# A change to a kernel

A Trainium2 kernel in Tile. Each change is traced through the code before it is run; then its result is given, and at the end why.

## The inputs

From the reference program:

~~~python
D_MODEL = 1024
BATCH = 1
SEQ = 2048
DEPTH = 2
GRID_W = 64
CTX_LEN = 256
D_CHUNK = D_MODEL // 4
D_ATTN = D_MODEL // 2
D_LRU = D_MODEL // 4
D_MIX = D_CHUNK + D_ATTN + D_LRU
CHUNK = 128
A_GROUPS = 4
A_GDIM = D_CHUNK // A_GROUPS
HEAD_DIM = 64
N_HEADS = D_ATTN // HEAD_DIM
N_KV_HEADS = N_HEADS // 4
GQA_GROUP = N_HEADS // N_KV_HEADS
D_KV = N_KV_HEADS * HEAD_DIM
Q_BLOCK = 128
ROPE_THETA = 10000.0
LRU_BLOCKS = 4
LRU_BDIM = D_LRU // LRU_BLOCKS
CONV_W = 4
LRU_C = 8.0
N_DIR = 2
IN_SPLITS = (D_CHUNK, D_CHUNK, D_CHUNK,
             D_ATTN, D_KV, D_KV, D_ATTN,
             D_LRU, D_LRU)
IN_OFFSETS = tuple(int(s) for s in np.cumsum(IN_SPLITS)[:-1])
D_IN = int(sum(IN_SPLITS))
ALPHA = (2.0 * DEPTH) ** 0.25
BETA = (8.0 * DEPTH) ** -0.25
LN_EPS = 1e-6
RMS_EPS = 1e-6
kernel_name = "hybrid_parallel_groups_dit_block"
_first_inputs = setup_inputs
_narrow_inputs = setup_inputs
~~~

The reference program's inputs, by name, type and shape:

~~~text
x: float32 [1, 2048, 1024]
c: float32 [1, 1024]
ctx: float32 [1, 256, 1024]
c_ctx: float32 [1024]
w_ada: float32 [2, 1024, 3072]
b_ada: float32 [2, 3072]
w_in: float32 [2, 1024, 2560]
a_norm_g: float32 [2, 256]
a_norm_b: float32 [2, 256]
a_ws: float32 [2, 4, 128, 128]
a_bs: float32 [2, 4, 128]
q_norm_g: float32 [2, 64]
k_norm_g: float32 [2, 64]
conv_w: float32 [2, 4, 256]
conv_b: float32 [2, 256]
lru_wr: float32 [2, 2, 4, 64, 64]
lru_br: float32 [2, 2, 256]
lru_wi: float32 [2, 2, 4, 64, 64]
lru_bi: float32 [2, 2, 256]
lru_lam: float32 [2, 2, 256]
w_o: float32 [2, 1024, 1024]
ln_g: float32 [2, 1024]
ln_b: float32 [2, 1024]
~~~

## The kernel

This version passes the check below. Parts that the changes do not touch are left out, as marked.

~~~python
import math
from contextlib import ExitStack
import concourse.bass as bass
import concourse.tile as tile
from concourse import mybir
from concourse._compat import with_exitstack
F32 = mybir.dt.float32
F16 = mybir.dt.float16
BF16 = mybir.dt.bfloat16
I32 = mybir.dt.int32
AF = mybir.ActivationFunctionType
OP = mybir.AluOpType
AX = mybir.AxisListType.X
PSUM = bass.MemoryType.PSUM
DRAM = bass.MemoryType.DRAM
D = 1024
KC = 8
SEQ = 2048
CTX = 256
TB = 256
NB = 1 + SEQ // TB
# ... lines 22 to 27 left out
def rows_bcast(src, n, parts=128):
    return bass.AP(tensor=src.tensor, offset=src.offset, ap=[[0, parts], [1, n]])
@with_exitstack
def tile_hybrid_groups(
    ctx: ExitStack, tc: tile.TileContext,
    x, c, ctxt, c_ctx, w_ada, b_ada, w_in, a_norm_g, a_norm_b, a_ws, a_bs,
    q_norm_g, k_norm_g, conv_w, conv_b, lru_wr, lru_br, lru_wi, lru_bi, lru_lam,
    w_o, ln_g, ln_b, rope, out,
):
    nc = tc.nc
    DEPTH = w_in.shape[0]
    V, S, G, T = nc.vector, nc.scalar, nc.gpsimd, nc.tensor
# ... lines 40 to 53 stand in the diff
    x1_d = dr.tile([SEQ, D], F32, name="x1_d")
    c1_d = dr.tile([CTX, D], F32, name="c1_d")
    KK = cst.tile([128, 2, NKT, 128], F16, name="KK")
# ... lines 57 to 101 stand in the diff
        wh = pool.tile([128, KC, w], F16, name=f"wh_{g}")
        wl = pool.tile([128, KC, w], F16, name=f"wl_{g}")
        Wt[l][g] = (wh, wl)
        for k in range(KC):
            wf = stage()
            nc.sync.dma_start(wf, w_in[l, k * 128:(k + 1) * 128, c0:c0 + w])
            if k % 2:
                S.activation(wh[:, k], wf, AF.Copy, scale=WS)
            else:
                G.tensor_scalar(wh[:, k], wf, WS, 1.0, op0=OP.mult, op1=OP.mult)
            V.scalar_tensor_tensor(wl[:, k], wf, WS, wh[:, k], op0=OP.mult, op1=OP.subtract)
            yield
    Wt = [{} for _ in range(DEPTH)]
    def pump(gens, n):
        while n and gens:
            try:
                next(gens[0])
                n -= 1
            except StopIteration:
                gens.pop(0)
    def layer(l):
        last = l == DEPTH - 1
        x_src = x[0] if l == 0 else x1_d
        c_src = ctxt[0] if l == 0 else c1_d
        x_dst = out[0] if last else x1_d
# ... lines 127 to 132 stand in the diff
        lp = lctx.enter_context(tc.tile_pool(name=f"lp{l}", bufs=1))
        hbl = [None, None]
        hbc = lp.tile([128, 2], F32, name="hbc")
        def z_phase():
            st = ExitStack()
# ... lines 138 to 215 stand in the diff
                cnt[0] += 1
                return zp.tile([128, 512], F32, name="wf", tag=t, bufs=2 if t in ("gt1", "lra", "sag") else 1)
            order = ["cc", "ag", "kv", "uv", "bg"]
            def ada_gate():
                for h in range(2):
                    ps = pp.tile([2, 512], F32, name="gtp", tag="zps", bufs=4)
                    c0 = 2 * D + h * 512
                    for k in range(KC):
                        w = zp.tile([128, 512], F32, name="wga", tag="xm", bufs=2)
                        nc.sync.dma_start(w, w_ada[l, k * 128:(k + 1) * 128, c0:c0 + 512])
                        yield
                        T.matmul(ps, vcs[:, k], w, start=(k == 0), stop=(k == KC - 1))
                    bt = zp.tile([2, 512], F32, name="gbt", tag="sbg")
# ... lines 229 to 238 stand in the diff
                n = TB
                rx = rxb[b]
                xr = zp.tile([128, 2, n], F32, name="xr", tag="xr")
                for cc in range(2):
                    V.tensor_scalar(xr[:, cc], rx[:, cc, 0:n], pc[:, 12 + cc:13 + cc], pc[:, 20 + cc:21 + cc],
# ... lines 244 to 254 left out
                for d in range(2):
                    gt = []
# ... lines 257 to 273 left out
                    th = zp.tile([128, 2, n], F32, name="th", tag="th")
                    S.activation(th, r, AF.Tanh)
                    a = zp.tile([128, 2, n], F32, name="lra", tag="lra", bufs=2)
                    S.activation(a, r, AF.Exp, scale=-1.0)
                    S.activation(r, a, AF.Square)
                    V.scalar_tensor_tensor(th, r, 1.0, th, op0=OP.add, op1=OP.mult)
                    S.activation(th, th, AF.Sqrt)
                    G.tensor_tensor(ig, ig, xr, op=OP.mult)
# ... lines 282 to 288 stand in the diff
                                                 0.0 if b == 0 else hfl[cc], op0=OP.mult, op1=OP.add)
                            hfl[cc] = hc[:, cc:cc + 1]
                        V.tensor_copy(hc, h[:, :, n - 1])
                        if full(b):
# ... lines 293 to 307 left out
            xT = {}
            side = []
            def start(g):
                if next(g, 0) is None:
                    side.append(g)
# ... lines 313 to 315 left out
                        side.remove(g)
            def prep(b):
                ci = 0 if b else 1
# ... lines 319 to 339 stand in the diff
                                     scale=adaT[l][1][:, k, ci:ci + 1])
                    ks = slice(2 * k2, 2 * k2 + 2)
                    G.tensor_scalar(xh[:, ks], xm, 1.0, 1.0, op0=OP.mult, op1=OP.mult)
                    V.tensor_tensor(xl[:, ks], xm, xh[:, ks], op=OP.subtract)
                xT[b] = (xh, xl)
            def nat(xT_b, t, g, c0=0):
                xh, xl = xT_b
# ... lines 347 to 349 left out
                ts = slice(t * 128, (t + 1) * 128)
# ... lines 351 to 355 left out
            def gmlp(b, uv, sag):
# ... lines 357 to 363 left out
                for t in range(2):
                    V.tensor_scalar(uv[:, t, 256:512], uv[:, t, 256:512], mv[:, t, 0:1], rv[:, t:t + 1],
                                    op0=OP.subtract, op1=OP.mult)
# ... lines 367 to 375 stand in the diff
                    yield
                ga = pp.tile([128, 4, 2, 64], F32, name="ga", tag="zps", bufs=4)
                for g in range(4):
                    gs = slice(g * 64, (g + 1) * 64)
                    T.matmul(ga[:, g], wsh[:, g], vh[:, :, gs], start=True, stop=False)
                    T.matmul(ga[:, g], wsh[:, g], vl[:, :, gs], start=False, stop=False)
                    T.matmul(ga[:, g], wsl[:, g], vh[:, :, gs], start=False, stop=True)
                for g in range(4):
                    gs = slice(g * 64, (g + 1) * 64)
                    V.scalar_tensor_tensor(sag[:, :, gs], ga[:, g], bs[:, g:g + 1], sag[:, :, gs],
                                           op0=OP.add, op1=OP.mult)
                yield
                yield
                yt = pp.tile([128, 2, n], F32, name="yt", tag="tr", bufs=2)
# ... lines 390 to 396 stand in the diff
            def heads(b, qk, ss):
                h0 = 0 if full(b) else 8
                nh = 10 - h0
# ... lines 400 to 407 left out
                for t in range(2):
# ... lines 409 to 411 left out
                    t1 = zp.tile([128, 10, 64], F32, name="t1", tag="t1")
# ... lines 413 to 416 left out
                    else:
                        rp = zp.tile([128, 2, 64], F32, name="rp", tag="rp")
                        r0 = (b - 1) * TB + t * 128
# ... lines 420 to 425 left out
                        t2 = zp.tile([128, 10, 64], F32, name="t2", tag="t2")
# ... lines 427 to 448 left out
                for t in range(2):
                    yield
                    kt = 2 * b + t
                    ts = slice(t * 128, (t + 1) * 128)
# ... lines 453 to 464 left out
                if full(b):
                    nc.sync.dma_start(QSd[b], QS)
            def block(b, bi):
                xh, xl = xTb = xT.pop(b)
                if bi + 1 < NB:
# ... lines 470 to 476 stand in the diff
                    cs = slice(cc * 128, (cc + 1) * 128)
                    for k in range(KC):
                        T.matmul(ps, wh[:, k, cs], xh[:, k], start=(k == 0), stop=False)
                        T.matmul(ps, wh[:, k, cs], xl[:, k], start=False, stop=False)
                        T.matmul(ps, wl[:, k, cs], xh[:, k], start=False, stop=(k == KC - 1))
# ... lines 482 to 485 left out
                    if cc == 1:
                        if b <= 1:
                            V.memset(rx[:, :, 0:2], 0.0)
                        else:
                            V.tensor_copy(rx[:, :, 0:2], rxb[b - 1][:, :, n:n + 2])
# ... lines 491 to 497 stand in the diff
                    if cc % 2:
                        tick()
                if full(b):
                    nc.sync.dma_start(LRd[b][1], sg)
                qk = [zp.tile([128, 10, 64], F32, name=f"qk{t}", tag="qk", bufs=2) for t in range(2)]
                ss = zp.tile([128, 2, 10], F32, name="ss", tag="ss")
                if full(b):
                    sag = zp.tile([128, 2, 256], F32, name="sag", tag="sag", bufs=2)
# ... lines 506 to 513 left out
                for t in range(2):
                    kt = 2 * b + t
                    c0 = 0 if full(b) else 256
# ... lines 517 to 528 left out
                if full(b):
# ... lines 530 to 535 left out
                    for t in range(2):
                        sbg = zp.tile([128, 512], F32, name="sbg", tag="sbg")
                        ps = nat(xTb, t, "bg")
                        S.activation(sbg, ps, AF.Silu, scale=IW)
                        nc.sync.dma_start(SBd[b][:, t], sbg)
# ... lines 541 to 547 stand in the diff
                    block(b, bi)
                    while bi + 1 < NB and border[bi + 1] not in xT:
                        tick()
# ... lines 551 to 560 stand in the diff
                        nc.sync.dma_start(lr[:, 0:3], LRd[b][0:3, :, cc].rearrange("a p t -> p a t"))
                        hb = lr[:, 2]
                    else:
                        nc.sync.dma_start(lr, LRd[b][:, :, cc].rearrange("a p t -> p a t"))
                        hb = p.tile([128, TB], F32, name="hb", tag=f"hb{cc}", bufs=2)
                        V.tensor_tensor_scan(hb[:, ::-1], lr[:, 2, ::-1], lr[:, 3, ::-1], hbl[cc],
                                             op0=OP.mult, op1=OP.add)
# ... lines 568 to 582 stand in the diff
            def wo_prep():
                for k in range(KC):
                    wf = p.tile([128, D], F32, name="wof", tag="xw", bufs=2)
                    nc.sync.dma_start(wf, w_o[l, k * 128:(k + 1) * 128])
                    yield
                    S.activation(OH[:, k], wf, AF.Copy, scale=WS)
                    V.scalar_tensor_tensor(OL[:, k], wf, WS, OH[:, k], op0=OP.mult, op1=OP.subtract)
                    yield
# ... lines 591 to 604 left out
            blk, sbs, yas = {}, {}, {}
            def load(b):
                QS = p.tile([128, 8, TB], F16, name="aQS", tag="aQS", bufs=2)
                nc.sync.dma_start(QS, QSd[b])
                QB = p.tile([65, 8, TB], F16, name="aQB", tag="aQB", bufs=2)
# ... lines 610 to 612 left out
                sb = p.tile([128, 2, 512], F32, name="asb", tag="asb", bufs=2)
                nc.sync.dma_start(sb, SBd[b])
                sbs[b] = sb
# ... lines 616 to 622 stand in the diff
                    load(b)
                QS, QB = blk[b]
                kv = h // 4
                nk = CTX + SEQ if b else CTX
                mz = MZ[u % 3]
                for t in range(2):
                    pm = p.tile([128, 5], F32, name="pm", tag="pm", bufs=4)
                    i = 0
                    for k0 in range(0, nk, 512):
                        w = min(512, nk - k0)
                        ps = pp.tile([128, 512], F32, name="sps", tag="sps", bufs=3)
# ... lines 634 to 637 left out
                        if i < 5 or t == 0:
                            yield
                    V.tensor_reduce(mz[:, t, 64:65], pm[:, :i], axis=AX, op=OP.max, negate=True)
                for _ in range(5):
                    yield
                mp = pp.tile([65, TB], F32, name="mp", tag="sps", bufs=3)
# ... lines 644 to 696 stand in the diff
                b, h = units[u]
                QS, QB = blk[b]
                kv = h // 4
# ... lines 700 to 714 left out
            def attend(u, j):
# ... lines 716 to 722 left out
                for i in range(2):
                    kt = 2 * j + i
                    for t in range(2):
                        ts = slice(t * 128, (t + 1) * 128)
# ... lines 727 to 744 left out
                for t in range(2):
                    hs = slice(h * 64, (h + 1) * 64)
                    V.scalar_tensor_tensor(yB[:, t, hs], ol[:, t], rc[:, t:t + 1], sb[:, t, hs],
                                           op0=OP.mult, op1=OP.mult)
                if h == 7:
                    wos.append(wo(b))
            def wo(b):
# ... lines 752 to 764 stand in the diff
                            T.transpose(ps[:, i, t * 128:(t + 1) * 128], yB[:, t, cc * 128:(cc + 1) * 128], idF)
                    cs = slice(2 * c2, 2 * c2 + 2)
                    S.activation(yt[:, 0, cs], ps, AF.Copy, scale=ysc(b))
                    V.scalar_tensor_tensor(yt[:, 1, cs], ps, ysc(b), yt[:, 0, cs], op0=OP.mult, op1=OP.subtract)
                    yield
                    yield
                def chunk(hl, k, ts):
                    if k < 2:
# ... lines 773 to 779 stand in the diff
                    nc.scalar.dma_start(xt, src[ts])
                    r = p.tile([128, D], F32, name="r", tag="r", bufs=2)
# ... lines 782 to 788 stand in the diff
                            T.matmul(ps, chunk(1, k, ts), OH[:, k, ns], start=False, stop=(k == 5))
                            if k != 5:
                                yield
                        V.tensor_tensor(r[:, ns], ps, gB[:, ci, ns], op=OP.mult)
                        V.scalar_tensor_tensor(r[:, ns], xt[:, ns], ALPHA, r[:, ns], op0=OP.mult, op1=OP.add)
# ... lines 794 to 801 left out
                    V.tensor_scalar(nm, mv[:, 0:1], rv, -1.0, op0=OP.mult, op1=OP.mult)
                    S.activation(r, r, AF.Identity, bias=nm, scale=rv)
                    G.tensor_tensor(r, r, lng, op=OP.mult)
                    G.tensor_tensor(r, r, lnb, op=OP.add)
# ... lines 806 to 811 stand in the diff
            mx = [maxp(u) for u in range(len(units))]
            def upto(u):
                while len(units) - len(mx) <= u and mx:
                    try:
                        next(mx[0])
                    except StopIteration:
                        mx.pop(0)
            fill = []
# ... lines 820 to 826 stand in the diff
                        yield
                rights.close()
                for a in prep:
                    yield
# ... lines 831 to 837 stand in the diff
                                                                        tag="xw", bufs=2)):
# ... lines 839 to 844 stand in the diff
                for s in range(len(steps) + LAG):
                    if s < len(steps):
# ... lines 847 to 850 left out
                        if len(units) - len(mx) < u + LOOK:
                            due += 16.0 / 9
                            n = int(due)
                            due -= n
                            pump(mx, n)
# ... lines 856 to 872 stand in the diff
_INS = ['x', 'c', 'ctx', 'c_ctx', 'w_ada', 'b_ada', 'w_in', 'a_norm_g', 'a_norm_b', 'a_ws', 'a_bs',
        'q_norm_g', 'k_norm_g', 'conv_w', 'conv_b', 'lru_wr', 'lru_br', 'lru_wi', 'lru_bi', 'lru_lam',
        'w_o', 'ln_g', 'ln_b']
_OUTS = [((1, 2048, 1024), 'float32')]
def rope_table(n=SEQ, grid_w=64, theta=10000.0, nf=16):
# ... lines 878 to 881 left out
    for half, idx in enumerate((pos // grid_w, pos % grid_w)):
        ang = idx.astype(np.float32)[:, None] * inv
# ... lines 884 to 887 left out
def kernel(**inputs):
# ... lines 889 to 895 left out
    for name in _INS + ["rope"]:
        a = rope_table() if name == "rope" else _np.ascontiguousarray(inputs[name])
        arrays[f"in_{name}_dram"] = a
        args.append(nc.dram_tensor(f"in_{name}_dram", a.shape, _mybir.dt.from_np(a.dtype), kind="ExternalInput").ap())
    for i, (shape, dtype) in enumerate(_OUTS):
        dt = _mybir.dt.from_np(_np.dtype(dtype))
        args.append(nc.dram_tensor(f"out_{i}_dram", shape, dt, kind="ExternalOutput").ap())
# ... lines 903 to 906 left out
~~~

## The check

Each version is built for the chip and then run in the instruction-level simulator with its race detector on. The run must end, and the outputs must be finite and agree with the reference within bounds. A version can fail by a data race, a semaphore race, a deadlock, NaN or inf, wrong values, a read of memory that it has not written, or a refusal by the build. The simulator fills memory that was never written with NaN and refuses most reads of bytes that still belong to an earlier tile. Tile gives a tile its slot at its first write; tiles of one tag take their slots in the order in which the code first writes them, while other ready work may be reordered; a deadlock over slots is found when the kernel is built.

## Change 1, to the kernel above

~~~diff
--- before.py
+++ after.py
@@ -40,14 +40,8 @@
     cst = ctx.enter_context(tc.tile_pool(name="cst", bufs=1))
     dr = ctx.enter_context(tc.tile_pool(name="dr", bufs=1, space=DRAM))
     idF = cst.tile([128, 128], F32, name="idF")
-    with tc.tile_pool(name="io", bufs=1) as p:
-        iot = p.tile([128, 128], I32, name="iot")
-        G.iota(iot, pattern=[[1, 128]], base=0, channel_multiplier=-1)
-        V.tensor_scalar(idF, iot, 0.0, None, op0=OP.is_equal)
     idH = cst.tile([128, 128], F16, name="idH")
-    V.tensor_copy(idH, idF)
     nhalf = cst.tile([128, 32], F32, name="nhalf")
-    V.memset(nhalf, -0.5)
     vcs = cst.tile([128, KC, 2], F32, name="vcs")
     adaT = [[cst.tile([128, KC, 2], F32, name=f"adaT{l}{j}") for j in range(2)] for l in range(DEPTH)]
     gate_d = [dr.tile([2, D], F32, name=f"gate_d{l}") for l in range(DEPTH)]
@@ -57,45 +51,53 @@
     KB = cst.tile([65, 2, NKT, 128], F16, name="KB")
     VX = cst.tile([128, NKT, 2, 130], F16, name="VX")
     MZ = [cst.tile([128, 2, 65], F16, name=f"MZ{i}") for i in range(3)]
-    V.memset(KB[64:65], 1.0)
-    V.memset(VX[:, :, :, 128:129], 1.0)
-    for m in MZ:
-        V.memset(m, 0.0)
     def rsq(pool, dst, src, scale, eps, n):
         t = pool.tile([128, n], F32, name="rsq_t", tag=f"rsq{n}", bufs=2)
         G.tensor_scalar(t, src, scale, eps, op0=OP.mult, op1=OP.add)
         G.tensor_tensor(dst, t, nhalf[:, :n], op=OP.pow)
-    with tc.tile_pool(name="c0", bufs=1) as p, tc.tile_pool(name="c0p", bufs=1, space=PSUM) as pp:
-        craw = p.tile([16, 128], F32, name="craw")
-        nc.sync.dma_start(craw[0:8], c.rearrange("o (k p) -> (o k) p", p=128))
-        nc.sync.dma_start(craw[8:16], c_ctx.rearrange("(k p) -> k p", p=128))
-        S.activation(craw, craw, AF.Silu)
-        cps = pp.tile([128, 2, KC], F32, name="cps")
-        T.transpose(cps.rearrange("p i k -> p (i k)"), craw, idF[:16, :16])
-        V.tensor_copy(vcs, cps.rearrange("p i k -> p k i"))
-    def ada(l, js):
-        with tc.tile_pool(name=f"ada{l}_{js[0]}", bufs=1, reuse_waits="tile") as p, \
-                tc.tile_pool(name=f"adap{l}_{js[0]}", bufs=1, space=PSUM, reuse_waits="tile") as pp:
-            for j in js:
-                acc = pp.tile([2, 2, 512], F32, name="acc", tag="acc", bufs=2)
+    def consts_late():
+        V.memset(nhalf, -0.5)
+        V.tensor_copy(idH, idF)
+        V.memset(VX[:, :, :, 128:129], 1.0)
+        for m in MZ:
+            V.memset(m, 0.0)
+        G.memset(KB[64:65], 1.0)
+    def ada_start():
+        with tc.tile_pool(name="c0", bufs=1) as p, tc.tile_pool(name="c0p", bufs=1, space=PSUM) as pp:
+            craw = p.tile([16, 128], F32, name="craw")
+            nc.scalar.dma_start(craw[0:8], c.rearrange("o (k p) -> (o k) p", p=128))
+            nc.scalar.dma_start(craw[8:16], c_ctx.rearrange("(k p) -> k p", p=128))
+            ws = []
+            for j in range(2):
                 for k in range(KC):
-                    w = p.tile([128, 2, 512], F32, name="wada", tag="wada", bufs=4)
-                    nc.sync.dma_start(w, w_ada[l, k * 128:(k + 1) * 128, j * D:(j + 1) * D]
+                    w = p.tile([128, 2, 512], F32, name=f"wada{j}{k}")
+                    nc.sync.dma_start(w, w_ada[0, k * 128:(k + 1) * 128, j * D:(j + 1) * D]
                                       .rearrange("p (a b) -> p a b", b=512))
+                    ws.append(w)
+            bts = []
+            for j in range(2):
+                bt = p.tile([2, D], F32, name=f"bt{j}")
+                nc.scalar.dma_start(bt, rows_bcast(b_ada[0, j * D:(j + 1) * D], D, 2))
+                bts.append(bt)
+            iot = p.tile([128, 128], I32, name="iot")
+            G.iota(iot, pattern=[[1, 128]], base=0, channel_multiplier=-1)
+            V.tensor_scalar(idF, iot, 0.0, None, op0=OP.is_equal)
+            S.activation(craw, craw, AF.Silu)
+            cps = pp.tile([128, 2, KC], F32, name="cps")
+            T.transpose(cps.rearrange("p i k -> p (i k)"), craw, idF[:16, :16])
+            V.tensor_copy(vcs, cps.rearrange("p i k -> p k i"))
+            for j in range(2):
+                acc = pp.tile([2, 2, 512], F32, name=f"acc{j}")
+                for k in range(KC):
                     for n in range(2):
-                        T.matmul(acc[:, n], vcs[:, k], w[:, n], start=(k == 0), stop=(k == KC - 1))
-                bt = p.tile([2, D], F32, name="bt", tag="bt", bufs=2)
-                nc.scalar.dma_start(bt, rows_bcast(b_ada[l, j * D:(j + 1) * D], D, 2))
-                row = p.tile([2, D], F32, name="row", tag="row", bufs=2)
-                V.scalar_tensor_tensor(row, acc.rearrange("p a b -> p (a b)"), 1.0 if j == 1 else 0.0,
-                                       bt, op0=OP.add, op1=OP.add)
-                if j == 2:
-                    nc.sync.dma_start(gate_d[l], row)
-                else:
-                    tp = pp.tile([128, KC, 2], F32, name="tp", tag="tp", bufs=2)
-                    for k in range(KC):
-                        T.transpose(tp[:, k], row[:, k * 128:(k + 1) * 128], idF[:2, :2])
-                    V.tensor_copy(adaT[l][j], tp)
+                        T.matmul(acc[:, n], vcs[:, k], ws[j * KC + k][:, n], start=(k == 0), stop=(k == KC - 1))
+                row = p.tile([2, D], F32, name=f"row{j}")
+                V.scalar_tensor_tensor(row, acc.rearrange("p a b -> p (a b)"), float(j), bts[j],
+                                       op0=OP.add, op1=OP.add)
+                tp = pp.tile([128, KC, 2], F32, name=f"tp{j}")
+                for k in range(KC):
+                    T.transpose(tp[:, k], row[:, k * 128:(k + 1) * 128], idF[:2, :2])
+                V.tensor_copy(adaT[0][j], tp)
     GRP = {"uv": (0, 512), "ag": (512, 512), "kv": (1024, 512), "bg": (1536, 512), "cc": (2048, 512)}
     def load_w(l, g, pool, stage):
         c0, w = GRP[g]
@@ -127,6 +129,7 @@
         QSd = [dr.tile([128, 8, TB], F16, name=f"QSd{l}_{b}") for b in range(NB)]
         SBd = [dr.tile([128, 2, 512], F32, name=f"SBd{l}_{b}") for b in range(NB)]
         YAd = [dr.tile([128, 2, 2, TB], F16, name=f"YAd{l}_{b}") for b in range(NB)]
+        YCd = [dr.tile([128, 2, 2, TB], F16, name=f"YCd{l}_{b}") for b in range(NB)]
         LRd = [dr.tile([4, 128, 2, TB], F32, name=f"LRd{l}_{b}") for b in range(NB)]
         full = lambda b: b > 0 or not last
         ysc = lambda b: 2.0 ** -4 if b else 2.0 ** -8
@@ -138,78 +141,7 @@
             wp = st.enter_context(tc.tile_pool(name=f"zw{l}", bufs=1, reuse_waits="tile"))
             zp = st.enter_context(tc.tile_pool(name=f"zp{l}", bufs=1, reuse_waits="tile"))
             pp = st.enter_context(tc.tile_pool(name=f"zps{l}", bufs=1, space=PSUM, reuse_waits="tile"))
-            prow = wp.tile([22, 128], F32, name="prow")
-            nc.scalar.dma_start(prow[0:4], lru_lam[l].rearrange("d (a p) -> (d a) p", p=128))
-            nc.scalar.dma_start(prow[4:8], lru_br[l].rearrange("d (a p) -> (d a) p", p=128))
-            nc.scalar.dma_start(prow[8:12], lru_bi[l].rearrange("d (a p) -> (d a) p", p=128))
-            nc.scalar.dma_start(prow[12:20], conv_w[l].rearrange("d (a p) -> (d a) p", p=128))
-            nc.scalar.dma_start(prow[20:22], conv_b[l].rearrange("(a p) -> a p", p=128))
-            tps = pp.tile([128, 512], F32, name="tps", tag="tr", bufs=2)
-            T.transpose(tps[:, 0:22], prow, idF[:22, :22])
-            pc = wp.tile([128, 22], F32, name="pc")
-            V.tensor_copy(pc, tps[:, 0:22])
-            sp = wp.tile([128, 4], F32, name="sp")
-            t0 = wp.tile([128, 4], F32, name="t0")
-            t1 = wp.tile([128, 4], F32, name="t1")
-            t2 = wp.tile([128, 4], F32, name="t2")
-            t3 = wp.tile([128, 4], F32, name="t3")
-            S.activation(t0, pc[:, 0:4], AF.Abs)
-            S.activation(t0, t0, AF.Exp, scale=-1.0)
-            V.tensor_scalar(t1, t0, 2.0, None, op0=OP.add)
-            V.reciprocal(t1, t1)
-            V.tensor_tensor(t1, t1, t0, op=OP.mult)
-            V.tensor_tensor(t2, t1, t1, op=OP.mult)
-            V.memset(t3, 1.0 / 17)
-            for i in range(7, -1, -1):
-                V.tensor_tensor(t3, t3, t2, op=OP.mult)
-                V.tensor_scalar(t3, t3, 1.0 / (2 * i + 1), None, op0=OP.add)
-            V.tensor_tensor(t3, t3, t1, op=OP.mult)
-            V.tensor_scalar(t3, t3, 2.0, None, op0=OP.mult)
-            V.tensor_scalar(t0, pc[:, 0:4], -1.0, 0.0, op0=OP.mult, op1=OP.max)
-            V.tensor_tensor(t3, t3, t0, op=OP.add)
-            V.tensor_scalar(sp, t3, 8.0, None, op0=OP.mult)
-            lwf = zp.tile([128, 2, 2, 2, 128], F32, name="lwf", tag="xn", bufs=2)
-            V.memset(lwf, 0.0)
-            for gi, src in enumerate((lru_wr, lru_wi)):
-                for d in range(2):
-                    for hb in range(2):
-                        nc.scalar.dma_start(
-                            lwf[hb * 64:(hb + 1) * 64, d, gi, :, hb * 64:(hb + 1) * 64],
-                            src[l, d].rearrange("(a h) i j -> h i a j", h=2)[hb])
-            lwh = wp.tile([128, 2, 2, 2, 128], F16, name="lwh")
-            V.tensor_copy(lwh, lwf)
-            lwl = wp.tile([128, 2, 2, 2, 128], F16, name="lwl")
-            V.tensor_tensor(lwl, lwf, lwh, op=OP.subtract)
-            wsf = zp.tile([128, 4, 128], F32, name="wsf", tag="xm", bufs=2)
-            nc.scalar.dma_start(wsf, a_ws[l].rearrange("g p q -> p g q"))
-            wsp = pp.tile([128, 512], F32, name="wsp", tag="tr", bufs=2)
-            for g in range(4):
-                T.transpose(wsp[:, g * 128:(g + 1) * 128], wsf[:, g], idF)
-            wsh = wp.tile([128, 4, 128], F16, name="wsh")
-            V.tensor_copy(wsh.rearrange("p g q -> p (g q)"), wsp)
-            wsl = wp.tile([128, 4, 128], F16, name="wsl")
-            V.tensor_tensor(wsl.rearrange("p g q -> p (g q)"), wsp, wsh.rearrange("p g q -> p (g q)"),
-                            op=OP.subtract)
-            bsr = wp.tile([4, 128], F32, name="bsr")
-            nc.scalar.dma_start(bsr, a_bs[l])
-            bsp = pp.tile([128, 512], F32, name="bsp", tag="tr", bufs=2)
-            T.transpose(bsp[:, 0:4], bsr, idF[:4, :4])
-            bs = wp.tile([128, 4], F32, name="bs")
-            V.tensor_copy(bs, bsp[:, 0:4])
-            ang = wp.tile([128, 256], F32, name="ang")
-            nc.scalar.dma_start(ang, rows_bcast(a_norm_g[l], 256))
-            anb = wp.tile([128, 256], F32, name="anb")
-            nc.scalar.dma_start(anb, rows_bcast(a_norm_b[l], 256))
-            gqk = wp.tile([128, 2, 64], F32, name="gqk")
-            nc.scalar.dma_start(gqk[:, 0], rows_bcast(q_norm_g[l], 64))
-            nc.scalar.dma_start(gqk[:, 1], rows_bcast(k_norm_g[l], 64))
-            V.tensor_scalar(gqk[:, 0], gqk[:, 0], 0.125, None, op0=OP.mult)
-            gsw = wp.tile([128, 2, 2, 2, 16], F32, name="gsw")
-            gq5 = gqk.rearrange("p a (h s f) -> p a h s f", h=2, s=2)
-            for a in range(2):
-                for s in range(2):
-                    V.tensor_copy(gsw[:, a, :, s], gq5[:, a, :, 1 - s])
-            stg = ["gt0", "gt1", "lra", "th", "xr", "hf", "sag", "sg", "sbg"]
+            stg = ["gt0", "gt1", "lra", "th", "xr", "sag", "sbg"]
             cnt = [0]
             def stage():
                 t = stg[cnt[0] % len(stg)]
@@ -229,10 +161,79 @@
                     nc.sync.dma_start(bt, rows_bcast(b_ada[l, c0:c0 + 512], 512, 2))
                     V.tensor_tensor(bt, bt, ps, op=OP.add)
                     nc.sync.dma_start(gate_d[l][:, h * 512:(h + 1) * 512], bt)
-            for i, g in enumerate(order):
-                if g not in Wt[l]:
-                    pump([load_w(l, g, wp, stage)], 100)
             W = Wt[l]
+            pc = sp = lwh = lwl = wsh = wsl = bs = ang = anb = gqk = gsw = None
+            def setup():
+                nonlocal pc, sp, lwh, lwl, wsh, wsl, bs, ang, anb, gqk, gsw
+                prow = zp.tile([26, 128], F32, name="prow", tag="xm", bufs=2)
+                nc.scalar.dma_start(prow[0:4], lru_lam[l].rearrange("d (a p) -> (d a) p", p=128))
+                nc.scalar.dma_start(prow[4:8], lru_br[l].rearrange("d (a p) -> (d a) p", p=128))
+                nc.scalar.dma_start(prow[8:12], lru_bi[l].rearrange("d (a p) -> (d a) p", p=128))
+                nc.scalar.dma_start(prow[12:20], conv_w[l].rearrange("d (a p) -> (d a) p", p=128))
+                nc.scalar.dma_start(prow[20:22], conv_b[l].rearrange("(a p) -> a p", p=128))
+                nc.scalar.dma_start(prow[22:26], a_bs[l])
+                gqk = wp.tile([128, 2, 64], F32, name="gqk")
+                nc.scalar.dma_start(gqk[:, 0], rows_bcast(q_norm_g[l], 64))
+                nc.scalar.dma_start(gqk[:, 1], rows_bcast(k_norm_g[l], 64))
+                ang = wp.tile([128, 256], F32, name="ang")
+                nc.scalar.dma_start(ang, rows_bcast(a_norm_g[l], 256))
+                anb = wp.tile([128, 256], F32, name="anb")
+                nc.scalar.dma_start(anb, rows_bcast(a_norm_b[l], 256))
+                lwh = wp.tile([128, 2, 2, 2, 128], F16, name="lwh")
+                lwl = wp.tile([128, 2, 2, 2, 128], F16, name="lwl")
+                for d in range(2):
+                    lwf = zp.tile([128, 2, 2, 128], F32, name="lwf", tag="xm", bufs=2)
+                    V.memset(lwf, 0.0)
+                    for gi, src in enumerate((lru_wr, lru_wi)):
+                        for hb in range(2):
+                            nc.scalar.dma_start(
+                                lwf[hb * 64:(hb + 1) * 64, gi, :, hb * 64:(hb + 1) * 64],
+                                src[l, d].rearrange("(a h) i j -> h i a j", h=2)[hb])
+                    V.tensor_copy(lwh[:, d], lwf)
+                    V.tensor_tensor(lwl[:, d], lwf, lwh[:, d], op=OP.subtract)
+                wsf = zp.tile([128, 4, 128], F32, name="wsf", tag="xm", bufs=2)
+                nc.scalar.dma_start(wsf, a_ws[l].rearrange("g p q -> p g q"))
+                yield
+                tps = pp.tile([128, 512], F32, name="tps", tag="tr", bufs=2)
+                T.transpose(tps[:, 0:26], prow, idF[:26, :26])
+                pc = wp.tile([128, 26], F32, name="pc")
+                V.tensor_copy(pc, tps[:, 0:26])
+                bs = pc[:, 22:26]
+                V.tensor_scalar(gqk[:, 0], gqk[:, 0], 0.125, None, op0=OP.mult)
+                gsw = wp.tile([128, 2, 2, 2, 16], F32, name="gsw")
+                gq5 = gqk.rearrange("p a (h s f) -> p a h s f", h=2, s=2)
+                for a in range(2):
+                    for s in range(2):
+                        V.tensor_copy(gsw[:, a, :, s], gq5[:, a, :, 1 - s])
+                sp = wp.tile([128, 4], F32, name="sp")
+                t0 = wp.tile([128, 4], F32, name="t0")
+                t1 = wp.tile([128, 4], F32, name="t1")
+                t2 = wp.tile([128, 4], F32, name="t2")
+                t3 = wp.tile([128, 4], F32, name="t3")
+                S.activation(t0, pc[:, 0:4], AF.Abs)
+                S.activation(t0, t0, AF.Exp, scale=-1.0)
+                V.tensor_scalar(t1, t0, 2.0, None, op0=OP.add)
+                V.reciprocal(t1, t1)
+                V.tensor_tensor(t1, t1, t0, op=OP.mult)
+                V.tensor_tensor(t2, t1, t1, op=OP.mult)
+                V.memset(t3, 1.0 / 17)
+                for i in range(7, -1, -1):
+                    V.tensor_tensor(t3, t3, t2, op=OP.mult)
+                    V.tensor_scalar(t3, t3, 1.0 / (2 * i + 1), None, op0=OP.add)
+                V.tensor_tensor(t3, t3, t1, op=OP.mult)
+                V.tensor_scalar(t3, t3, 2.0, None, op0=OP.mult)
+                V.tensor_scalar(t0, pc[:, 0:4], -1.0, 0.0, op0=OP.mult, op1=OP.max)
+                V.tensor_tensor(t3, t3, t0, op=OP.add)
+                V.tensor_scalar(sp, t3, 8.0, None, op0=OP.mult)
+                yield
+                wsp = pp.tile([128, 512], F32, name="wsp", tag="tr", bufs=2)
+                for g in range(4):
+                    T.transpose(wsp[:, g * 128:(g + 1) * 128], wsf[:, g], idF)
+                wsh = wp.tile([128, 4, 128], F16, name="wsh")
+                V.tensor_copy(wsh.rearrange("p g q -> p (g q)"), wsp)
+                wsl = wp.tile([128, 4, 128], F16, name="wsl")
+                V.tensor_tensor(wsl.rearrange("p g q -> p (g q)"), wsp, wsh.rearrange("p g q -> p (g q)"),
+                                op=OP.subtract)
             rxb = [None] * NB
             hfl = [None, None]
             def lru(b):
@@ -282,7 +283,7 @@
                     bx = ig
                     V.tensor_tensor(bx, th, ig, op=OP.mult)
                     if d == 0:
-                        h = zp.tile([128, 2, n], F32, name="hf", tag="hf")
+                        h = r
                         hc = zp.tile([128, 2], F32, name="hc", tag="hc", bufs=2)
                         for cc in range(2):
                             V.tensor_tensor_scan(h[:, cc], a[:, cc], bx[:, cc],
@@ -319,21 +320,25 @@
                 src = x_src[(b - 1) * TB:b * TB] if b else c_src
                 xh = zp.tile([128, KC, n], F16, name="xh", tag="xh", bufs=2)
                 xl = zp.tile([128, KC, n], F16, name="xl", tag="xl", bufs=2)
-                xn = []
-                for t in range(2):
-                    xt = zp.tile([128, D], F32, name="xn", tag="xn", bufs=2)
-                    nc.sync.dma_start(xt, src[t * 128:(t + 1) * 128])
-                    xn.append(xt)
+                xn = {}
+                def xload(h):
+                    for t in range(2):
+                        xt = zp.tile([128, 512], F32, name="xn", tag="xn", bufs=3)
+                        nc.sync.dma_start(xt, src[t * 128:(t + 1) * 128, h * 512:(h + 1) * 512])
+                        xn[t, h] = xt
+                xload(0)
                 yield
                 yield
                 for k2 in range(KC // 2):
                     yield
+                    if k2 == 1:
+                        xload(1)
                     tr = pp.tile([128, 2, n], F32, name="tr", tag="tr", bufs=2)
                     xm = zp.tile([128, 2, n], F32, name="xm", tag="xm", bufs=2)
                     for i in range(2):
                         k = 2 * k2 + i
                         for t in range(2):
-                            T.transpose(tr[:, i, t * 128:(t + 1) * 128], xn[t][:, k * 128:(k + 1) * 128], idF)
+                            T.transpose(tr[:, i, t * 128:(t + 1) * 128], xn[t, k // 4][:, k % 4 * 128:(k % 4 + 1) * 128], idF)
                     for i in range(2):
                         k = 2 * k2 + i
                         S.activation(xm[:, i], tr[:, i], AF.Identity, bias=adaT[l][0][:, k, ci:ci + 1],
@@ -367,9 +372,9 @@
                 vv = uv[:, :, 256:512]
                 G.tensor_tensor(vv, vv, ang[:, None, :].to_broadcast([128, 2, 256]), op=OP.mult)
                 G.tensor_tensor(vv, vv, anb[:, None, :].to_broadcast([128, 2, 256]), op=OP.add)
-                vh = zp.tile([128, 2, 256], F16, name="vh", tag="vh")
+                vhl = zp.tile([128, 2, 2, 256], F16, name="vhl", tag="vhl")
+                vh, vl = vhl[:, 0], vhl[:, 1]
                 G.tensor_scalar(vh, vv, 1.0, 1.0, op0=OP.mult, op1=OP.mult)
-                vl = zp.tile([128, 2, 256], F16, name="vl", tag="vl")
                 V.tensor_tensor(vl, vv, vh, op=OP.subtract)
                 G.tensor_tensor(sag, sag, uv[:, :, 0:256], op=OP.mult)
                 for _ in range(3):
@@ -390,7 +395,7 @@
                 for cc in range(2):
                     for t in range(2):
                         T.transpose(yt[:, cc, t * 128:(t + 1) * 128], sag[:, t, cc * 128:(cc + 1) * 128], idF)
-                ya = zp.tile([128, 2, 2, n], F16, name="ya", tag="ya")
+                ya = zp.tile([128, 2, 2, n], F16, name="ya", tag="vhl")
                 S.activation(ya[:, 0], yt, AF.Copy, scale=ysc(b))
                 V.scalar_tensor_tensor(ya[:, 1], yt, ysc(b), ya[:, 0], op0=OP.mult, op1=OP.subtract)
                 nc.sync.dma_start(YAd[b], ya)
@@ -470,7 +475,7 @@
                     start(prep(border[bi + 1]))
                 rx = zp.tile([128, 2, n + 3], F32, name="rx", tag="rx", bufs=2)
                 rxb[b] = rx
-                sg = zp.tile([128, 2, n], F32, name="sg", tag="sg")
+                sg = zp.tile([128, 2, n], F32, name="sg", tag="sbg")
                 wh, wl = W["cc"]
                 for cc in range(4 if full(b) else 2):
                     ps = pp.tile([128, n], F32, name="cps", tag="zc", bufs=2)
@@ -491,7 +496,7 @@
                             V.tensor_copy(rxb[b - 1][:, :, n + 2:n + 3], rx[:, :, 2:3])
                         if b == 0 or b == NB - 1:
                             V.memset(rx[:, :, n + 2:n + 3], 0.0)
-                        if bi == 1 - full(0):
+                        if bi == 1:
                             start(lru(0))
                         if b >= 2:
                             start(lru(b - 1))
@@ -541,7 +546,14 @@
                         tick()
             border = list(range(NB)) if full(0) else [1, 0] + list(range(2, NB))
             with tc.manual_schedule(engines={nc.tensor.engine}):
-                pump([prep(border[0])], 100)
+                if border[0] in xpre:
+                    xT[border[0]] = xpre.pop(border[0])
+                else:
+                    pump([prep(border[0])], 100)
+                for g in order:
+                    if g not in Wt[l]:
+                        pump([load_w(l, g, wp, stage)], 100)
+                start(setup())
                 for bi, b in enumerate(border):
                     if l == 0 and bi == 1:
                         start(ada_gate())
@@ -551,10 +563,9 @@
                 while side:
                     tick()
             st.close()
-        def lru_back(p, YC):
+        def lru_back(p):
             order = ([0] if full(0) else []) + list(range(NB - 1, 0, -1))
             for b in order:
-                bs_ = slice(b * TB, (b + 1) * TB)
                 for cc in range(2):
                     lr = p.tile([128, 4, TB], F32, name="lr", tag="lr", bufs=2)
                     if b == 0:
@@ -568,15 +579,15 @@
                         hbl[cc] = hb[:, 0:1]
                     G.tensor_tensor(lr[:, 0], lr[:, 0], hb, op=OP.add)
                     G.tensor_tensor(lr[:, 0], lr[:, 0], lr[:, 1], op=OP.mult)
-                    S.activation(YC[:, 0, cc, bs_], lr[:, 0], AF.Copy, scale=ysc(b))
-                    V.scalar_tensor_tensor(YC[:, 1, cc, bs_], lr[:, 0], ysc(b), YC[:, 0, cc, bs_],
-                                           op0=OP.mult, op1=OP.subtract)
+                    yc = p.tile([128, 2, TB], F16, name="yc", tag="yc", bufs=2)
+                    S.activation(yc[:, 0], lr[:, 0], AF.Copy, scale=ysc(b))
+                    V.scalar_tensor_tensor(yc[:, 1], lr[:, 0], ysc(b), yc[:, 0], op0=OP.mult, op1=OP.subtract)
+                    nc.sync.dma_start(YCd[b][:, :, cc], yc)
                     yield
         def att_phase():
             st = ExitStack()
             p = st.enter_context(tc.tile_pool(name=f"ap{l}", bufs=1, reuse_waits="tile"))
             wp = st.enter_context(tc.tile_pool(name=f"aw{l}", bufs=1, reuse_waits="tile"))
-            YC = wp.tile([128, 2, 2, CTX + SEQ], F16, name="YC")
             pp = st.enter_context(tc.tile_pool(name=f"aps{l}", bufs=1, space=PSUM, reuse_waits="tile"))
             OH = wp.tile([128, KC, D], F16, name="OH")
             OL = wp.tile([128, KC, D], F16, name="OL")
@@ -616,7 +627,9 @@
             def load_ya(b):
                 ya = p.tile([128, 2, 2, TB], F16, name="aya", tag="aya", bufs=2)
                 nc.sync.dma_start(ya, YAd[b])
-                yas[b] = ya
+                yc = p.tile([128, 2, 2, TB], F16, name="ayc", tag="ayc", bufs=2)
+                nc.sync.dma_start(yc, YCd[b])
+                yas[b] = (ya, yc)
             def maxp(u):
                 b, h = units[u]
                 if h == 0:
@@ -644,53 +657,53 @@
                 for t in range(2):
                     T.matmul(mp[:, t * 128:(t + 1) * 128], mz[:, t], idH, start=True, stop=True)
                 S.copy(QB[64:65, h], mp[64:65])
-            def ada_dve(l2):
-                one = p.tile([128, 1], F32, name="one", tag="one")
-                V.memset(one, 1.0)
+            def ada_pe(l2):
                 for j in (1, 0, 2):
-                    nci = 1 if (j == 2 and l2 == DEPTH - 1) else 2
-                    gt = p.tile([128, 2, KC], F32, name="agt", tag="agt")
                     for h in range(2):
                         c0 = j * D + h * 512
-                        acc = p.tile([128, 2, 512], F32, name="acc", tag="acc")
+                        acc = pp.tile([2, 512], F32, name="acc", tag="mm", bufs=1)
+                        brow = p.tile([128, 512], F32, name="brow", tag="brow")[0:2]
+                        nc.sync.dma_start(brow, rows_bcast(b_ada[l2, c0:c0 + 512], 512, 2))
                         for k in range(KC):
-                            w = p.tile([128, 512], F32, name="wad", tag="xw", bufs=2)
+                            w = p.tile([128, 512], F32, name="wad", tag="wad", bufs=3)
                             nc.sync.dma_start(w, w_ada[l2, k * 128:(k + 1) * 128, c0:c0 + 512])
                             yield
-                            for i in range(nci):
-                                if k == 0:
-                                    V.tensor_scalar(acc[:, i], w, vcs[:, k, i:i + 1], None, op0=OP.mult)
-                                else:
-                                    V.scalar_tensor_tensor(acc[:, i], w, vcs[:, k, i:i + 1], acc[:, i],
-                                                           op0=OP.mult, op1=OP.add)
-                                yield
-                        brow = p.tile([1, 512], F32, name="brow", tag="brow")
-                        nc.sync.dma_start(brow, rows_bcast(b_ada[l2, c0:c0 + 512], 512, 1))
-                        for _ in range(5):
-                            yield
-                        tp = pp.tile([128, 2, 4], F32, name="atp", tag="sps", bufs=3)
-                        for i in range(nci):
-                            for k in range(4):
-                                ks = slice(k * 128, (k + 1) * 128)
-                                T.matmul(tp[:, i, k:k + 1], acc[:, i, ks], one, start=True, stop=False)
-                                T.matmul(tp[:, i, k:k + 1], brow[:, ks], one[0:1], start=False, stop=True)
-                        hs = slice(4 * h, 4 * h + 4)
-                        if j < 2:
-                            V.tensor_scalar(adaT[l2][j][:, hs], tp.rearrange("p i k -> p k i"), float(j), None,
-                                            op0=OP.add)
-                        else:
-                            V.tensor_copy(gt[:, 0:nci, hs], tp[:, 0:nci])
+                            T.matmul(acc, vcs[:, k], w, start=(k == 0), stop=(k == KC - 1))
+                        V.scalar_tensor_tensor(brow, acc, float(j == 1), brow, op0=OP.add, op1=OP.add)
+                        if j == 2:
+                            nc.sync.dma_start(gate_d[l2][:, h * 512:(h + 1) * 512], brow)
+                            continue
                         yield
-                    if j < 2:
-                        continue
+                        yield
+                        tp = pp.tile([128, 4, 2], F32, name="atp", tag="sps", bufs=3)
+                        for k in range(4):
+                            T.transpose(tp[:, k], brow[:, k * 128:(k + 1) * 128], idF[:2, :2])
+                        V.tensor_copy(adaT[l2][j][:, 4 * h:4 * h + 4], tp)
+            def prep_ahead(l2, b, pool):
+                xh = pool.tile([128, KC, TB], F16, name="xhp")
+                xl = pool.tile([128, KC, TB], F16, name="xlp")
+                for t in range(2):
+                    ts = slice(t * 128, (t + 1) * 128)
+                    xt = p.tile([128, D], F32, name="pxn", tag="pxn")
+                    r0 = (b - 1) * TB + t * 128
+                    nc.sync.dma_start(xt, x1_d[r0:r0 + 128])
                     for _ in range(4):
                         yield
-                    gp = pp.tile([16, 128], F32, name="agp", tag="sps", bufs=3)
-                    T.transpose(gp[0:8 * nci], gt[:, 0:nci].rearrange("p i k -> p (i k)"), idF)
-                    gs = p.tile([16, 128], F32, name="ags", tag="ags")
-                    V.tensor_copy(gs[0:8 * nci], gp[0:8 * nci])
-                    nc.sync.dma_start(gate_d[l2][0:nci].rearrange("i (k q) -> (i k) q", q=128), gs[0:8 * nci])
-                    yield
+                    for q in range(2):
+                        tr = pp.tile([128, 4, 128], F32, name="ptr", tag="sps", bufs=3)
+                        xm = p.tile([128, 4, 128], F32, name="pxm", tag="brow")
+                        for i in range(4):
+                            k = 4 * q + i
+                            T.transpose(tr[:, i], xt[:, k * 128:(k + 1) * 128], idF)
+                        for i in range(4):
+                            k = 4 * q + i
+                            S.activation(xm[:, i], tr[:, i], AF.Identity, bias=adaT[l2][0][:, k, 0:1],
+                                         scale=adaT[l2][1][:, k, 0:1])
+                        ks = slice(4 * q, 4 * q + 4)
+                        G.tensor_scalar(xh[:, ks, ts], xm, 1.0, 1.0, op0=OP.mult, op1=OP.mult)
+                        V.tensor_tensor(xl[:, ks, ts], xm, xh[:, ks, ts], op=OP.subtract)
+                        yield
+                xpre[b] = (xh, xl)
             yBs = {}
             pvs, pls = {}, {}
             def scores(u, j):
@@ -752,13 +765,18 @@
                 yB = yBs.pop(b)
                 blk.pop(b)
                 sbs.pop(b)
-                ya = yas.pop(b)
+                ya, yc = yas.pop(b)
                 ci = 0 if b else 1
                 src = x_src[(b - 1) * TB:b * TB] if b else c_src
                 dst = x_dst[(b - 1) * TB:b * TB] if b else c1_d
                 yt = p.tile([128, 2, 4, TB], F16, name="yt", tag="yt", bufs=1)
+                def ptile(shape, name):
+                    if not tail[0]:
+                        return pp.tile(shape, F32, name=name, tag="mm", bufs=1)
+                    tail[0] += 1
+                    return pp.tile(shape, F32, name=name, tag="sps", bufs=3)
                 for c2 in range(2):
-                    ps = pp.tile([128, 2, TB], F32, name="ytp", tag="mm", bufs=1)
+                    ps = ptile([128, 2, TB], "ytp")
                     for i in range(2):
                         for t in range(2):
                             cc = 2 * c2 + i
@@ -773,7 +791,7 @@
                         return ya[:, hl, k, ts]
                     if k < 6:
                         return yt[:, hl, k - 2, ts]
-                    return YC[:, hl, k - 6, b * TB + ts.start:b * TB + ts.stop]
+                    return yc[:, hl, k - 6, ts]
                 for t in range(2):
                     ts = slice(t * 128, (t + 1) * 128)
                     xt = p.tile([128, D], F32, name="xt", tag="xw", bufs=2)
@@ -782,7 +800,7 @@
                     st6 = p.tile([128, 2, 6], F32, name="st6", tag="st6", bufs=2)
                     for nh in range(2):
                         ns = slice(nh * 512, (nh + 1) * 512)
-                        ps = pp.tile([128, 512], F32, name="wops", tag="mm", bufs=1)
+                        ps = ptile([128, 512], "wops")
                         for k in (0, 1, 6, 7, 2, 3, 4, 5):
                             T.matmul(ps, chunk(0, k, ts), OH[:, k, ns], start=(k == 0), stop=False)
                             T.matmul(ps, chunk(0, k, ts), OL[:, k, ns], start=False, stop=False)
@@ -806,6 +824,7 @@
                     nc.scalar.dma_start(dst[ts], r)
                     yield
             wos = []
+            tail = [0]
             LAG = 3
             LOOK = 2
             steps = [(u, j) for u, (b, h) in enumerate(units) for j in range(NKT // 2 if b else 1)]
@@ -820,7 +839,7 @@
             rights = ExitStack()
             lrp = rights.enter_context(tc.tile_pool(name=f"lr{l}", bufs=1, side="right", reuse_waits="tile"))
             def fill_main():
-                back, prep = lru_back(lrp, YC), wo_prep()
+                back, prep = lru_back(lrp), wo_prep()
                 for a in back:
                     yield
                     if next(prep, None) is None:
@@ -831,7 +850,7 @@
                 if not last:
                     wpool = wst.enter_context(tc.tile_pool(name=f"wpre{l}", bufs=1, side="right",
                                                            reuse_waits="tile"))
-                    for a in ada_dve(l + 1):
+                    for a in prep_ahead(l + 1, 1, wpool):
                         yield
                     for g in PRE:
                         for a in load_w(l + 1, g, wpool, lambda: p.tile([128, 512], F32, name="wfp",
@@ -839,6 +858,7 @@
                             yield
                             yield
             fill = [fill_main()]
+            adas = [] if last else [ada_pe(l + 1)]
             with tc.manual_schedule(engines={nc.tensor.engine}):
                 upto(1)
                 due = 0.0
@@ -856,17 +876,24 @@
                     if s >= LAG:
                         attend(*steps[s - LAG])
                     pump(wos, 1)
-                    if s % 3 or s < 60:
+                    pump(adas, 1)
+                    if s == 70:
+                        pump(adas, 1000)
+                    if s < 60 or (s > 120 and s % 3):
                         pump(fill, 1)
                 pump(fill, 1000)
+                tail[0] = 1
                 pump(wos, 1000)
             st.close()
         z_phase()
         wst.close()
         att_phase()
     PRE = ("cc", "ag")
+    xpre = {}
     wst = ExitStack()
-    ada(0, (0, 1))
+    with tc.manual_schedule(engines={nc.tensor.engine, nc.sync.engine, nc.scalar.engine}):
+        ada_start()
+    consts_late()
     for l in range(DEPTH):
         with ExitStack() as lctx:
             layer(l)
~~~

### Trace

1. Hunks in order.
 - Start: idF, idH, nhalf, and the KB, VX and MZ fills move into `ada_start()` or `consts_late()`. Pool c0 holds 16 `wada` tiles, bt, row and iot. Pool c0p holds cps, acc0/1 and tp0/1.
 - New DRAM tiles `YCd`.
 - z_phase: constants become the generator `setup()`, on tag "xm" bufs 2 and pool wp. The stage list drops "hf" and "sg".
 - lru: `h = r`.
 - prep: half-row xn tiles, tag "xn" bufs 3.
 - gmlp: vh/vl/ya share tag "vhl". sg moves to "sbg". lru(0) starts at `bi == 1`.
 - Driver: `xpre`, weights after prep, `start(setup())`.
 - lru_back writes YCd through tag "yc". load_ya adds "ayc".
 - `ada_dve` becomes `ada_pe`, and `prep_ahead` is new. wo gets `ptile`. The fill and adas pump schedule changes.

2. c0 SBUF: 16 × 4096 B plus four 4096 B tiles plus small ones, about 81 KiB, with only the constants beside it. With tensor, sync and scalar in code order, scalar runs the craw loads, the bt loads, then Silu. Sync has loads that wait for no data and no slot. No cycle.

3. Is nhalf, idH, VX, MZ or KB row 64 read before being filled? `consts_late()` is called before `layer(0)`, and ada_start names none of them. `G.memset` on KB is an SBUF write, which GpSimd may do. Closed.

4. Are `pc`, `gsw` or `wsh` still None when used? `start(setup())` runs segment one. The first block is full in both layers (0, then 1), so cc = 1 and cc = 3 each tick: segment two, then segment three. heads and gmlp come later in that block, and lru(0) now begins at bi 1. All names are bound, and `bs = pc[:, 22:26]` matches prow rows 22:26.

5. Tag xm in setup: prow and wsf stay live until segments two and three, while the two lwf tiles end inside segment one. The side prep's first xm write comes at its third tick, after both transposes have been traced. The transposes need nothing that a later xm tile produces.

6. Tag xn: xload(1) opens tiles three and four. The fourth needs an xn half-0 tile released, whose last reads are the k2 = 1 transposes traced just after. PE's next instructions are those transposes, and they do not read the new tiles. k//4 picks half 0 for k 0..3 and half 1 for k 4..7.

7. sg on "sbg" bufs 1: written at cc 2 and 3, then tick, then `nc.sync.dma_start(LRd[b][1], sg)`. ada_gate's gbt could be traced in that tick and wait for sg. Only tensor is in manual order, and sg's store needs no PE work behind gbt, so the store can go ahead. "vhl": vh/vl are last read by the ga matmuls before ya is written. This also resolves.

8. `h = r`: r's last printed read is the `th` op before the scan, and the scan reads a and ig. Lines 257 to 273 and 293 to 307 are left out. Nothing printed conflicts.

9. `prep_ahead(l + 1, 1, wpool)` loads `x1_d[r0:r0 + 128]` with b = 1, so rows 0:128 and then 128:256. Who writes them? In layer 0 `x_dst` is x1_d, and only wo(b) for b ≥ 1 stores there: `nc.scalar.dma_start(dst[ts], r)`. wo(0) stores to c1_d. Is the load traced after wo(1)?

10. fill_main's yields before prep_ahead, layer 0: lru_back's order is [0] plus 8..1, nine blocks × 2 cc = 18 yields. For each, fill_main yields, calls `next(prep, None)` (None for a bare yield and also when exhausted, so the test is always true) and yields again: 36 in all. wo_prep has 8 × 2 = 16 yields, so it is exhausted by the 17th call and `for a in prep` adds none.

11. Pumps: `if s < 60 or (s > 120 and s % 3)` pumps fill at every s from 0. Pumps 1 to 36 are s = 0..35. Pump 37, at s = 36, closes rights, opens wpool, enters prep_ahead and traces the x1_d load for t = 0. Pump 43, s = 42, traces the one for t = 1. The gate at 120 comes too late: prep_ahead's 12 yields all fit below s = 60.

12. When is wo(b ≥ 1) first possible? wo is appended after h == 7 in attend, LAG = 3 steps behind. A block with b ≥ 1 takes 8 heads × 9 steps = 72 steps, and b = 0 takes 8. The unit order is left out, but if block 1 is first its wo is appended about s = 74, and if block 0 is first about s = 82. Either way, at s = 36 no instruction writing x1_d has been traced.

13. Can Tile repair this? Dependencies follow traced accesses, so a load traced before every store has no producer. x1_d, a DRAM tile first written later, has no content at that read.

14. adaT[1] for prep_ahead: ada_pe yields 10 per half for j = 1 and j = 0, so the fourth transpose group is traced at adas pump 41, s = 40. The activations are traced at fill pump 41, also s = 40, and adas is pumped first. That order just holds.

15. YCd: block 1 is the last of lru_back, stored about s = 34, while load_ya's call site is not printed. If it is called early for block 1, it too reads unwritten DRAM. Undecided from the printed lines.

16. wo's ptile: tags mm and sps are both one-bank tiles ([2, TB] F32 is 2048 B). tail switches only after fill is drained. Reusing brow as `[0:2]` of a 128-partition tile is legal for a PE transpose with idF[:2, :2].

17. Weighing: the load of x1_d rows 0:256 at s = 36 and s = 42 precedes every write of x1_d on all schedules, because the trace order itself is wrong. The forecast is a read of never-written memory, either refused at the unwritten tile or met as unwritten DRAM. NaN from the fill is the second form it could take. The possible early YCd read would be the same kind of fault.

Verdict before the run: it reads memory that it has not written, or goes out of bounds (chance of passing: 5 in 100).

### Result

The version deadlocked.

~~~text
DeadlockException: Deadlock detected!
Tile pxm_7266 (needed by I-7271, InstActivation from kernel.py::700) is waiting for a slot of tag 'brow' of pool 'ap0' (bufs=1); all of that tag's slots are held by brow_7261.
Tile aQS_9623 (needed by I-9624, InstDMACopy from kernel.py::619) is waiting for a slot of tag 'aQS' (without tag= or offset=, a tile's tag is its name) of pool 'ap0' (bufs=2); all of that tag's slots are held by aQS_5971, aQS_7843.
Tile aQB_9625 (needed by I-9626, InstDMACopy from kernel.py::621) is waiting for a slot of tag 'aQB' (without tag= or offset=, a tile's tag is its name) of pool 'ap0' (bufs=2); all of that tag's slots are held by aQB_5973, aQB_7845.
Tile asb_9871 (needed by I-9872, InstDMACopy from kernel.py::625) is waiting for a slot of tag 'asb' (without tag= or offset=, a tile's tag is its name) of pool 'ap0' (bufs=2); all of that tag's slots are held by asb_6051, asb_8075.
Tile aya_11235 (needed by I-11236, InstDMACopy from kernel.py::629) is waiting for a slot of tag 'aya' (without tag= or offset=, a tile's tag is its name) of pool 'ap0' (bufs=2); all of that tag's slots are held by aya_7648, aya_9439.
Tile ayc_11237 (needed by I-11238, InstDMACopy from kernel.py::631) is waiting for a slot of tag 'ayc' (without tag= or offset=, a tile's tag is its name) of pool 'ap0' (bufs=2); all of that tag's slots are held by ayc_7650, ayc_9441.
Tile wfp_9355 (needed by I-9356, InstDMACopy from kernel.py::109) is waiting for a slot of tag 'xw' of pool 'ap0' (bufs=2); all of that tag's slots are held by xt_8249, xt_8748.
Tile wad_7550 (needed by I-7551, InstDMACopy from kernel.py::669) is waiting for a slot of tag 'wad' (without tag= or offset=, a tile's tag is its name) of pool 'ap0' (bufs=3); all of that tag's slots are held by wad_7434, wad_7476, wad_7520.
[cut]
~~~

## Trying a fix

The cut message's first line has pxm_7266, written by I-7271, waiting for the one slot of tag 'brow', held by brow_7261. `ada_pe`'s pump 41 (s = 40) traces the j = 2 brow; the same step's fill pump traces `prep_ahead`'s first pxm. That brow ends only after its eighth matmul, at s = 48. Meanwhile the tr tiles of s = 40, 41 and 46 wait on pxm and hold all three sps slots, so tensor, kept in code order, never reaches that matmul. Steps 9 to 13 found the other fault of the same placing: x1_d is loaded before any store. A repair must trace `prep_ahead` after `ada_pe` and wo(1). A separate tag would cure only the deadlock; running `prep_ahead` after the PRE loads serves both.

~~~diff
--- before.py
+++ after.py
@@ -851,6 +851,4 @@
                     wpool = wst.enter_context(tc.tile_pool(name=f"wpre{l}", bufs=1, side="right",
                                                            reuse_waits="tile"))
-                    for a in prep_ahead(l + 1, 1, wpool):
-                        yield
                     for g in PRE:
                         for a in load_w(l + 1, g, wpool, lambda: p.tile([128, 512], F32, name="wfp",
@@ -858,4 +856,6 @@
                             yield
                             yield
+                    for a in prep_ahead(l + 1, 1, wpool):
+                        yield
             fill = [fill_main()]
             adas = [] if last else [ada_pe(l + 1)]
~~~

The PRE loads take fill pumps 37 to 68, so the gate at 120 falls inside them and the x1_d loads come at s = 133 and 142. `ada_pe` has ended by s = 70. Block 1's wo starts near s = 74 or 82 and shows about 34 yields, likely finished by s = 120. No tile or space is added. Left-out yields and faults in layer 1, which the deadlock hid, remain the risk; a pass is likelier than not. Chance of passing: 77 in 100.

The patched version passed the check.

The pass confirms that `prep_ahead` after the PRE loads clears the slot cycle and brings no read of unwritten x1_d; the patched version was not run on a chip. It cures the fault for the check, but the order rests on pump counts and left-out yields. The overlap of `prep_ahead` with `ada_pe` is given up. Tracing `prep_ahead` after all of `ada_pe` is thus not a must: a tag of its own for `pxm`, with `prep_ahead` held back until `wo(1)` has traced its stores, should also serve. A wait alone, at the old place, would not do: tensor keeps code order, so the transposes of `prep_ahead` would stand before the matmuls of `wo(1)` that they wait for.

## Why change 1 failed

Under Tile's slot handling, a tile of a one-slot tag waits for the last use of the tile before it. That is safe only if the last use needs nothing queued, in an engine kept in code order, behind work that waits for the new tile. Before the change `brow` had one user. The x1_d fault has its own rule: a load traced before every store has no producer. Formerly x1_d was read only in the next layer.

On a chip. The build stops while the instructions are being ordered, so no program exists and nothing reaches a chip.

The trace in hindsight. No step compared the lifetimes on tag `brow`. Step 16 looked at `tag="brow")[0:2]` only as an operand shape, and `xm = p.tile(..., name="pxm", tag="brow")` was never quoted. Step 14 came within one line: it put the adas pump and the activations in the same step, and stopped at adaT being ready instead of asking which tile that pump had just opened.

Steps 9 to 13 found a separate ordering fault that does hold in the code. It was not run, because the build stopped first; the patched version no longer has it, since `prep_ahead` now follows the PRE loads. Step 17 erred in ranking it first while the slot cycle had gone unchecked.

To carry over. When two interleaved generators share a one-slot tag, run their pumps side by side and ask at each new tile whether the other's tile is still live, and whether its release depends on instructions that stand, in a queue kept in code order, behind work that waits for the new tile.
